# A change to a kernel

A Trainium2 kernel in raw Bass. Each change is traced through the code before it is run; then its result is given, and at the end why.

## The inputs

From the reference program:

~~~python
D_MODEL = 1024
BATCH = 1
SEQ = 512
DEPTH = 2
RMS_EPS = 1e-6
NEG_INF = -1e30
Q_BLOCK = 128
GLA_HEADS = 4
GLA_DK = 64
GLA_DV = 128
GLA_GATE_RANK = 16
GLA_TAU = 16.0
GLA_CHUNK = 64
DSA_HEADS = 4
DSA_HEAD_DIM = 64
IDX_HEADS = 8
IDX_DIM = 32
DSA_TOPK = 256
MLA_HEADS = 4
MLA_Q_RANK = 192
MLA_KV_RANK = 128
MLA_NOPE_DIM = 64
MLA_ROPE_DIM = 32
MLA_V_DIM = 64
MLA_QK_DIM = MLA_NOPE_DIM + MLA_ROPE_DIM
ROPE_THETA = 10000.0
D_FF = 4 * D_MODEL
GLA_WIDTH = GLA_HEADS * GLA_DV
DSA_WIDTH = DSA_HEADS * DSA_HEAD_DIM
MLA_WIDTH = MLA_HEADS * MLA_V_DIM
D_MIX = GLA_WIDTH + DSA_WIDTH + MLA_WIDTH
IN_SPLITS = (
    GLA_HEADS * GLA_DK,
    GLA_HEADS * GLA_DK,
    GLA_WIDTH,
    GLA_WIDTH,
    GLA_GATE_RANK,
    DSA_WIDTH,
    DSA_WIDTH,
    DSA_WIDTH,
    IDX_HEADS * IDX_DIM,
    IDX_DIM,
    IDX_HEADS,
    MLA_Q_RANK,
    MLA_KV_RANK,
    MLA_ROPE_DIM,
)
D_IN = sum(IN_SPLITS)
kernel_name = "hybrid_gla_dsa_mla_parallel_heads"
def setup_inputs(seed: int = 0) -> dict:
    key = jax.random.key(seed)
    ks = jax.random.split(key, 24)
    f32 = jnp.float32
    def dense(k, shape, fan_in, scale=1.0):
        return jax.random.normal(k, shape, f32) * (scale * fan_in ** -0.5)
    def gain(k, shape):
        return 1.0 + 0.02 * jax.random.normal(k, shape, f32)
    res_scale = (2 * DEPTH) ** -0.5
    return {
        "x": jax.random.normal(ks[0], (BATCH, SEQ, D_MODEL), f32),
        "attn_norm": gain(ks[1], (DEPTH, D_MODEL)),
        "w_in": dense(ks[2], (DEPTH, D_MODEL, D_IN), D_MODEL),
        "gla_gate_up": dense(ks[3], (DEPTH, GLA_GATE_RANK, GLA_HEADS * GLA_DK), GLA_GATE_RANK),
        "gla_gate_bias": 0.1 * jax.random.normal(ks[4], (DEPTH, GLA_HEADS * GLA_DK), f32),
        "gla_out_norm": gain(ks[5], (DEPTH, GLA_HEADS, GLA_DV)),
        "dsa_q_norm": gain(ks[6], (DEPTH, DSA_HEAD_DIM)),
        "dsa_k_norm": gain(ks[7], (DEPTH, DSA_HEAD_DIM)),
        "dsa_out_norm": gain(ks[8], (DEPTH, DSA_HEADS, DSA_HEAD_DIM)),
        "mla_q_latent_norm": gain(ks[9], (DEPTH, MLA_Q_RANK)),
        "mla_kv_latent_norm": gain(ks[10], (DEPTH, MLA_KV_RANK)),
        "mla_w_uq": dense(ks[11], (DEPTH, MLA_Q_RANK, MLA_HEADS * MLA_QK_DIM), MLA_Q_RANK),
        "mla_w_ukv": dense(ks[12], (DEPTH, MLA_KV_RANK, MLA_HEADS * (MLA_NOPE_DIM + MLA_V_DIM)), MLA_KV_RANK),
        "mla_q_norm": gain(ks[13], (DEPTH, MLA_QK_DIM)),
        "mla_k_norm": gain(ks[14], (DEPTH, MLA_QK_DIM)),
        "mla_out_norm": gain(ks[15], (DEPTH, MLA_HEADS, MLA_V_DIM)),
        "w_out": dense(ks[16], (DEPTH, D_MIX, D_MODEL), D_MIX, res_scale),
        "mlp_norm": gain(ks[17], (DEPTH, D_MODEL)),
        "w_up": dense(ks[18], (DEPTH, D_MODEL, D_FF), D_MODEL),
        "w_down": dense(ks[19], (DEPTH, D_FF, D_MODEL), D_FF, res_scale),
    }
def setup_inputs(seed=0):
    import zlib
    import numpy as np
    out = dict(_drawn_inputs(seed))
    spreads = {}
    factors = {'gla_gate_bias': 3.843,
     'gla_out_norm': 6.698,
     'dsa_q_norm': 6.673,
     'dsa_k_norm': 6.726,
     'dsa_out_norm': 6.32,
     'mla_q_latent_norm': 7.266,
     'mla_kv_latent_norm': 4.711,
     'mla_q_norm': 6.879,
     'mla_k_norm': 7.346,
     'mla_out_norm': 5.911,
     'mlp_norm': 3.119}
    for name, (base, spread) in spreads.items():
        noise = np.random.default_rng([zlib.crc32(name.encode()), seed]).standard_normal(out[name].shape)
        drawn = base * np.exp(spread * noise) if base else spread * noise
        out[name] = __import__('jax').numpy.asarray(drawn.astype(out[name].dtype))
    for name, factor in factors.items():
        out[name] = (out[name] * factor).astype(out[name].dtype)
    return out
~~~

## The kernel

This version passes the check below. Parts that the changes do not touch are left out, as marked.

~~~python
from contextlib import ExitStack
import numpy as np
import concourse.bass as bass
from concourse import mybir
F32 = mybir.dt.float32
F32R = mybir.dt.float32r
ALU = mybir.AluOpType
ACT = mybir.ActivationFunctionType
P = 128
T = 512
D = 1024
KB = D // P
TB = T // P
# ... lines 14 to 18 left out
GLA_H, GLA_DK, GLA_DV, RANK, TAU, CHUNK = 4, 64, 128, 16, 16.0, 64
H, DH = 4, 64
IDX_H, IDX_D = 8, 32
# ... lines 22 to 25 left out
QK = NOPE + ROPE
# ... lines 27 to 29 left out
GQ, GK, GV, GG, GLR, DQ, DK, DV, IQ, IK, IW, CQ, CKV, KR, D_IN = _C
UNITS = ["iq0", "iq1", "small", "dv", "dv", "dv", "cq", "ckv", "dq0", "dq1", "dk0", "dk1",
         "gq0", "gq1", "gk0", "gk1", "gg0", "gg1", "gg2", "gg3", "gv", "gv", "gv", "gv"]
# ... lines 33 to 39 left out
DVW = H * DH + IDX_H + RANK
DV_BLOCKS = [(0, 3), (3, 6), (6, 8)]
G_ATTN, G_MLP, G_BIAS, G_GLA, G_DQ, G_DK, G_DSA, G_QLAT, G_KVLAT, G_MQ, G_MK, G_MLA = (
# ... lines 43 to 59 left out
        self.sem = ctx.enter_context(nc.semaphore(name))
        self.per, self.start = per, start
    def at(self, layer, k):
        return self.sem, layer * self.per + (self.start + k + 1)
# ... lines 64 to 66 left out
USES = (
    [("iq0", 0), ("xstat", 6), ("iq1", 1), ("rcol", 7), ("small", 0),
     ("dv0", 4), ("dv1", 5), ("dv2", 6), ("dv3", 7), ("cq", 1), ("glr", 6)]
    + [(f"rel{i}", 2 + i % 2) for i in range(3 * IDX_H)]
    + [("ckv", 0), ("gz0", 4), ("gz1", 5), ("dq0", 1), ("cqst", 6), ("ckvst", 7)]
    + [("dq1", 0), ("dqst0", 2), ("mq0", 4), ("dk0", 1), ("mqst0", 6), ("mrot0", 7)]
    + [("dqst1", 3), ("mq1", 5), ("dk1", 0), ("mqst1", 6), ("mrot1", 7), ("dkst0", 2), ("mq2", 4)]
    + [("gq0", 1), ("mqst2", 6), ("mrot2", 7), ("dkst1", 3), ("mq3", 5)]
    + [("gq1", 0), ("mqst3", 6), ("mrot3", 7), ("krot", 2), ("mk0", 4)]
# ... lines 76 to 89 left out
class Banks:
# ... lines 91 to 101 left out
    def filled(self, l, name):
        b, _, k = self.place[name]
        return self.fill[b], l * self.fills[b] + (k + 1)
    def vacant(self, l, name):
        b, k, _ = self.place[name]
        return self.free[b], l * self.per[b] + (k + 1)
    def freed(self, l, name):
        b, k, _ = self.place[name]
        return self.free[b], l * self.per[b] + (k + 2)
    def on_fill(self, name):
        return self.fill[self.place[name][0]], 1
    def on_read(self, name):
        return self.free[self.place[name][0]], 1
NORMS = (["cqst", "ckvst", "dqst0", "mqst0", "dqst1", "mqst1", "dkst0", "mqst2", "dkst1", "mqst3"]
         + [f"mkst{h}" for h in range(H)] + [f"gst{h}" for h in range(GLA_H)]
# ... lines 117 to 123 stand in the diff
        slab = ctx.enter_context(nc.sbuf_tensor("slab", [P, 207 * 256], F32))
        del slab
        base = (base + 31) // 32 * 32
        cursor = [base]
        def place(name, shape, dt=F32, at=None):
            words = int(np.prod(shape[1:]))
            off = cursor[0] if at is None else at
            if at is None:
                cursor[0] += (4 * words + 31) // 32 * 32
                assert cursor[0] <= base + 207 * 1024, (name, cursor[0] - base)
            t = nc.alloc_sbuf_tensor_at(name, list(shape), dt, offset=off)
            return t, off
        x, _ = place("x", [P, KB, T])
        xgh, _ = place("xgh", [P, KB, T], F32R)
# ... lines 138 to 143 left out
        ke, ke0 = place("ke", [P, 2, TB, 256])
        gvt, _ = place("gvt", [P, TB, GLA_H * GLA_DV])
# ... lines 146 to 163 left out
        gg, _ = place("gg", [P, GLA_H, T])
        sel, _ = place("sel", [P, SEL_AT[4]])
        dvt, _ = place("dvt", [P, TB, DVW])
        pb, pb0 = place("pb", [P, 2, T])
# ... lines 168 to 173 left out
        tf, _ = place("tf", [P, 2, T])
# ... lines 175 to 178 left out
        ones, _ = place("ones", [P, P])
        rcol, _ = place("rcol", [P, TB])
# ... lines 181 to 193 left out
        def gain(c, lo=0, hi=P):
            return par[lo:hi, c:c + 1]
        B = Banks(ctx, nc)
        def S(name, per=1, start=0):
# ... lines 198 to 213 left out
        zeroed = S("zeroed", 6)
# ... lines 215 to 219 left out
        exp_ready = S("exp_ready", 2)
        nsq_ready = S("nsq_ready", N_NORM)
        nrs_ready = S("nrs_ready", N_NORM, start=1)
        nrs_used = S("nrs_used", N_NORM, start=2)
# ... lines 224 to 227 left out
        gexp_ready = S("gexp_ready", GLA_H)
# ... lines 229 to 244 left out
        act_chain = S("act_chain", ACT_LINKS)
        block = ctx.enter_context(nc.Block())
        def unit_done(l, u):
            if u >= N_IN:
                return B.filled(l, f"out{u - N_IN}")
            if UNITS[u] == "dv":
                return B.filled(l, "dv3") if u == 5 else token_spent.at(l, u - 3)
            if UNITS[u] == "gv":
                return B.filled(l, "gv3") if u == 23 else token_spent.at(l, u - 20 + 2)
            return B.filled(l, UNITS[u])
# ... lines 255 to 257 left out
        def norm_index(name):
            return NORMS.index(name)
# ... lines 260 to 274 left out
        def _(pool):
            pool.memset(ones[:], 1.0).then_inc(ones_ready.sem, 1)
            def sum_squares(l, half):
                for k in range(KB):
# ... lines 279 to 283 left out
                    else:
                        pool.wait_ge(*sq_summed.at(l, e - 1))
                        op = pool.tensor_tensor(lnb[:], lnb[:], sqb[:, k % 2], ALU.add)
                    op.then_inc(sq_summed.sem, 1)
            with pool.Fori(0, DEPTH) as l:
# ... lines 289 to 293 left out
                pool.memset(ikp[:], 0.0).then_inc(zeroed.sem, 1)
                pool.memset(dqp[:], 0.0).then_inc(zeroed.sem, 1)
                pool.memset(gqp[:], 0.0).then_inc(zeroed.sem, 1)
                pool.wait_ge(*lo_ready.at(l, POOL_LOW[0] + AHEAD - 1))
                for u in POOL_LOW:
# ... lines 299 to 301 left out
                    if u == 7:
                        pool.wait_ge(*B.filled(l, "rel23"))
                        alone(pool)
                        pool.memset(sct[:], 0.0).then_inc(zeroed.sem, 1)
                    if u == 19:
                        pool.wait_ge(*B.filled(l, "mv1"))
                        alone(pool)
                    if u in (19, 21):
                        pool.memset(ke[:, (u - 19) // 2], 0.0).then_inc(zeroed.sem, 1)
                sum_squares(l, 1)
                with pool.Fori(0, GROUPS) as g:
                    for d in range(KB):
                        pool.wait_ge(dn_freed[d % 2].sem, l * 16 + g * 4 + (d // 2 + 2))
                        pool.tensor_tensor(x[:, d], x[:, d], rsb[:, d % 2], ALU.add).then_inc(x_ready.sem, 1)
        @block.tensor
        def _(pe):
            def weights_ready(l, u):
                pe.wait_ge(*lo_ready.at(l, u))
            def n_block(k):
                return slice(k * P, (k + 1) * P)
# ... lines 322 to 336 left out
            def token_units(l, u0, blocks, width, stem):
                for i, (ka, kb) in enumerate(blocks):
# ... lines 339 to 341 left out
                    for tb in range(TB):
                        bank = B[f"{stem}{tb}"]
                        if i == 0:
                            pe.wait_ge(*B.vacant(l, f"{stem}{tb}"))
                        for k in range(ka, kb):
                            c = (k - ka) * width
                            r_h, r_l = wh[:, s, c:c + width], wl[:, s, c:c + width]
                            a_h = xgh[:, k, tb * P:(tb + 1) * P]
                            a_l = xgl[:, k, tb * P:(tb + 1) * P]
# ... lines 351 to 354 left out
                        if i == len(blocks) - 1 and tb < TB - 1:
                            m.then_inc(*B.on_fill(f"{stem}{tb}"))
# ... lines 357 to 360 left out
            def stat(l, name, lhsT, rhs, rows=P):
                pe.wait_ge(*nsq_ready.at(l, norm_index(name)))
                pe.wait_ge(*B.vacant(l, name))
                pe.matmul(B[name][0:rows, :], lhsT, rhs, start=True, stop=True).then_inc(*B.on_fill(name))
            def sq_of(name):
                return sqb[:, norm_index(name) % 2]
            pe.wait_ge(const_loaded, 16)
            pe.wait_ge(*ones_ready.at(0, 0))
            with pe.Fori(0, DEPTH) as l:
# ... lines 370 to 373 left out
                def total(name, half):
                    pe.wait_ge(*sq_summed.at(l, half * KB + KB - 1))
                    pe.wait_ge(*B.vacant(l, name))
                    pe.matmul(B[name][:], ones[:], lnb[:], start=True, stop=True).then_inc(*B.on_fill(name))
                def mla_q(h):
                    name = f"mq{h}"
                    pe.wait_ge(*nrs_used.at(l, 0))
# ... lines 381 to 386 left out
                def mla_q_rest(h):
                    stat(l, f"mqst{h}", ones[0:QK, 0:QK], sq_of(f"mqst{h}")[0:QK], QK)
# ... lines 389 to 391 left out
                    pe.matmul(B[f"mrot{h}"][64:QK], con[64:QK, C_ROT:C_ROT + ROPE], tf[64:QK, h % 2],
                              start=True, stop=True).then_inc(*B.on_fill(f"mrot{h}"))
                def mla_k(h):
                    name = f"mk{h}"
                    pe.wait_ge(*nrs_used.at(l, 1))
# ... lines 397 to 400 left out
                def mla_k_stat(h):
                    name = f"mkst{h}"
                    pe.wait_ge(*nsq_ready.at(l, norm_index(name)))
                    pe.wait_ge(*krsq_ready.at(l, 0))
                    pe.wait_ge(*B.vacant(l, name))
                    pe.matmul(B[name][0:QK], ones[0:NOPE, 0:QK], sq_of(name)[0:NOPE], start=True, stop=False)
                    pe.matmul(B[name][0:QK], ones[64:QK, 0:QK], cqn[64:QK, 1], start=False, stop=True)\
                        .then_inc(*B.on_fill(name))
                def mla_v(i):
                    name = f"mv{i}"
                    pe.wait_ge(*B.vacant(l, name))
                    vcols = par[:, W_UKV:N_PAR].rearrange("p (h c) -> p h c", h=H)[:, :, NOPE:NOPE + DH]
                    for j in range(2):
                        tb = 2 * i + j
                        m = pe.matmul(B[name][:, j * 256:(j + 1) * 256], ckvn[:, tb * P:(tb + 1) * P], vcols,
                                      start=True, stop=True)
                    m.then_inc(*B.on_fill(name))
                unit(0, before=x_part)
                total("xstat", 0)
                unit(1)
                pe.wait_ge(*rb_ready.at(l, 0))
                pe.wait_ge(*B.vacant(l, "rcol"))
                for tb in range(TB):
                    m = pe.transpose(B["rcol"][:, tb * P:(tb + 1) * P], rb[:, tb * P:(tb + 1) * P], ident)
                m.then_inc(*B.on_fill("rcol"))
# ... lines 426 to 431 stand in the diff
                    m = pe.transpose(B["glr"][0:RANK, tb * P:(tb + 1) * P],
                                     dvt[:, tb, DVW - RANK:DVW], ident)
                m.then_inc(*B.on_fill("glr"))
                pe.wait_ge(*B.freed(l, "iq1"))
                pe.wait_ge(*ik_ready.at(l, 3))
                for i, (qb, h) in enumerate(REL):
                    pe.wait_ge(*B.vacant(l, f"rel{i}"))
                    n = (qb + 1) * P
                    pe.matmul(B[f"rel{i}"][:, 0:n], iqT[:, h // 4, qb * P:(qb + 1) * P], ikp[:, h % 4, 0:n],
                              start=True, stop=True).then_inc(*B.on_fill(f"rel{i}"))
                unit(7)
                pe.wait_ge(*B.freed(l, "glr"))
                for pr in range(2):
                    pe.wait_ge(*B.vacant(l, f"gz{pr}"))
# ... lines 446 to 448 left out
                pe.wait_ge(*nsq_ready.at(l, 0))
                pe.wait_ge(*B.vacant(l, "cqst"))
                pe.matmul(B["cqst"][:], ones[:], sqb[:, 0], start=True, stop=False)
                pe.matmul(B["cqst"][:], ones[0:64, :], lnb[0:64], start=False, stop=True)\
                    .then_inc(*B.on_fill("cqst"))
                stat(l, "ckvst", ones[:], sq_of("ckvst"))
# ... lines 455 to 491 left out
                for pr in range(2):
                    pe.wait_ge(*kend_ready.at(l, pr))
                    pe.wait_ge(*B.vacant(l, f"ketr{pr}"))
                    for tb in range(TB):
                        m = pe.transpose(B[f"ketr{pr}"][:, tb * P:(tb + 1) * P],
                                         tf[:, pr, tb * P:(tb + 1) * P], ident)
                    m.then_inc(*B.on_fill(f"ketr{pr}"))
                unit(19)
                token_units(l, 20, [(0, 2), (2, 4), (4, 6), (6, 8)], GLA_H * GLA_DV, "gv")
                for tb in range(TB):
                    pe.wait_ge(*B.freed(l, f"gv{tb}"))
                pe.wait_ge(*B.freed(l, "ketr1"))
                for pr in range(2):
                    for half in range(2):
                        name = f"inc{pr}{half}"
                        pe.wait_ge(*B.vacant(l, name))
                        for c in range(4 * half, min(4 * half + 4, NCHUNK - 1)):
                            for hp in range(2):
                                h = 2 * pr + hp
                                m = pe.matmul(B[name][hp * 64:(hp + 1) * 64, (c % 4) * P:(c % 4 + 1) * P],
                                              ke[:, c % 2, c // 2, h * GLA_DK:(h + 1) * GLA_DK],
                                              gvt[:, c // 2, h * GLA_DV:(h + 1) * GLA_DV], start=True, stop=True)
                        m.then_inc(*B.on_fill(name))
                pe.wait_ge(*B.freed(l, "gq1"))
                pe.wait_ge(*B.freed(l, "gk1"))
                def gla_scores(h):
                    pe.wait_ge(*B.vacant(l, f"gs{h}"))
                    for tb in range(TB):
                        tk = slice(tb * P, (tb + 1) * P)
                        m = pe.matmul(B[f"gs{h}"][:, tk], kinv[:, h // 2, tk], gqp[:, h, tk], start=True, stop=True)
                    m.then_inc(*B.on_fill(f"gs{h}"))
                def gla_out(h):
                    name = f"go{h}"
                    pe.wait_ge(*B.vacant(l, name))
                    pe.wait_ge(*B.freed(l, f"gs{h}"))
                    if h == 0:
                        pe.wait_ge(*B.freed(l, "inc11"))
                    for tb in range(TB):
                        pe.matmul(B[name][:, tb * P:(tb + 1) * P], gvt[:, tb, h * GLA_DV:(h + 1) * GLA_DV],
                                  sct[:, h % 2, tb], start=True, stop=False)
                        for c in (2 * tb, 2 * tb + 1):
# ... lines 533 to 540 left out
                for h in range(GLA_H):
# ... lines 542 to 544 left out
                    if h >= 1:
                        stat(l, f"gst{h - 1}", ones[:], sq_of(f"gst{h - 1}"))
                stat(l, "gst3", ones[:], sq_of("gst3"))
# ... lines 548 to 566 left out
                def weigh(j):
# ... lines 568 to 572 left out
                    pe.wait_ge(*B.freed(l, f"pt{j}"))
                    v = vm if j < H * TB else dvt
# ... lines 575 to 579 left out
                pe.wait_ge(*nrs_used.at(l, norm_index("mkst3")))
                pe.wait_ge(*B.freed(l, "mv1"))
# ... lines 582 to 599 left out
                def mlp_unit(s, waits, src_h, src_l, filled, before=None):
# ... lines 601 to 608 left out
                    m.then_inc(filled.sem, 1)
# ... lines 610 to 633 left out
                pe.wait_ge(*B.freed(l, "out6"))
# ... lines 635 to 643 left out
        def _(act):
# ... lines 645 to 647 left out
            def split(s, loads):
                act.wait_ge(raw_loaded[s], 16 * loads)
                act.activation(wh[:, s], raw[:, s], ACT.Copy).then_inc(hi_ready.sem, 1)
# ... lines 651 to 653 left out
            with act.Fori(0, DEPTH) as l:
                links = [0]
                def link(ins):
                    links[0] += 1
                    ins.then_inc(act_chain.sem, 1)
                    act.wait_ge(*act_chain.at(l, links[0] - 1))
                def next_unit(u):
                    act.wait_ge(*unit_done(l, u))
                    split(u % 2, l * (N_UNIT // 2) + ((u + AHEAD) // 2 + 1))
                def gained(k, e, dst, g):
                    act.activation(dst[:, k], x[:, k], ACT.Copy, scale=gain(g + k)).then_inc(xh_ready.sem, 1)
                    if e >= 2:
                        act.wait_ge(*sq_summed.at(l, e - 2))
                    act.activation(sqb[:, k % 2], x[:, k], ACT.Square).then_inc(sq_ready.sem, 1)
                def square(name, src, rows=slice(0, P), wait=None):
# ... lines 669 to 674 stand in the diff
                    act.wait_ge(*nrs_ready.at(l, i - 1))
                    act.activation(lnb[0:rows], B[name][0:rows, :], ACT.Ln, scale=1.0 / n, bias=eps[0:rows])\
                        .then_inc(*B.on_read(name))
                    act.wait_ge(*B.freed(l, name))
                    act.wait_ge(*nrs_used.at(l, i - 2))
                    act.activation(rsb[0:rows, i % 2], lnb[0:rows], ACT.Exp, scale=-0.5).then_inc(nrs_ready.sem, 1)
                act.wait_ge(par_loaded, 16 * l + 16)
                for k in range(KB):
                    act.wait_ge(*x_ready.at(l, k - KB))
                    gained(k, k, xgh, G_ATTN)
                def tasks(u):
                    if u == 0:
                        act.wait_ge(*B.filled(l, "xstat"))
                        act.activation(rb[:], B["xstat"][:], ACT.Ln, scale=1.0 / D, bias=eps)\
                            .then_inc(*B.on_read("xstat"))
                        act.wait_ge(*B.freed(l, "xstat"))
                        act.activation(rb[:], rb[:], ACT.Exp, scale=-0.5).then_inc(rb_ready.sem, 1)
                    if u == 2:
                        act.wait_ge(*ik_ready.at(l, 0))
                        for j in (0, 1, 3):
                            act.activation(ikp[32 * j:32 * j + 32, j], ikp[64:96, 2], ACT.Copy)\
# ... lines 696 to 698 left out
                    if u == 6:
                        act.wait_ge(*B.filled(l, "glr"))
                        act.activation(glrs[:], B["glr"][0:RANK, :], ACT.Copy).then_inc(*B.on_read("glr"))
                        for i, (qb, h) in enumerate(REL):
                            n = (qb + 1) * P
                            act.wait_ge(*B.filled(l, f"rel{i}"))
                            if i >= 2:
                                act.wait_ge(*rel_used.at(l, i - 2))
                            act.activation(sqb[:, i % 2, 0:n], B[f"rel{i}"][:, 0:n], ACT.Relu)\
                                .then_inc(*B.on_read(f"rel{i}"))
                    if u == 7:
                        for pr in range(2):
                            act.wait_ge(*B.filled(l, f"gz{pr}"))
                            bias = gain(G_BIAS + pr)
                            act.activation(tf[:, pr], B[f"gz{pr}"][:], ACT.Identity, bias=bias)
                            act.activation(e2[:, pr], B[f"gz{pr}"][:], ACT.Abs, bias=bias)\
                                .then_inc(*B.on_read(f"gz{pr}"))
                            act.wait_ge(*B.freed(l, f"gz{pr}"))
                            link(act.activation(e2[:, pr], e2[:, pr], ACT.Exp, scale=-1.0))
                            act.activation(e2[:, pr], e2[:, pr], ACT.Ln, bias=ones[:, 0:1])\
                                .then_inc(gate_ready.sem, 1)
                        act.wait_ge(*rel_used.at(l, 3 * IDX_H - 1))
                        act.wait_ge(*B.freed(l, "cq"))
                        act.activation(lnb[0:64], cqn[0:64, 1], ACT.Square)
                        square("cqst", cqn[:, 0])
                        square("ckvst", ckvn[:], wait=B.freed(l, "ckv"))
                    if u == 8:
                        for pr in range(2):
                            act.wait_ge(*decay_ready.at(l, pr))
                            act.activation(e1[:, pr], tf[:, pr], ACT.Exp, scale=1.0 / TAU)
                            act.activation(e2[:, pr], tf[:, pr], ACT.Exp, scale=-1.0 / TAU)\
                                .then_inc(exp_ready.sem, 1)
                        factor("cqst", Q_RANK)
# ... lines 732 to 753 stand in the diff
                        square("mkst0", B["mk0"][0:NOPE, :], slice(0, NOPE), wait=B.filled(l, "mk0"))
                    if 14 <= u <= 17:
                        if u < 17:
                            h = u - 13
                            square(f"mkst{h}", B[f"mk{h}"][0:NOPE, :], slice(0, NOPE), wait=B.filled(l, f"mk{h}"))
                        factor(f"mkst{u - 14}", QK, QK)
                    if u in (17, 18):
                        i = u - 17
                        act.wait_ge(*B.filled(l, f"mv{i}"))
                        act.activation(vm[:, 2 * i:2 * i + 2], B[f"mv{i}"][:].rearrange("p (t c) -> p t c", t=2), ACT.Copy)\
                            .then_inc(*B.on_read(f"mv{i}"))
                    if 16 <= u <= 19:
                        h = u - 16
                        act.wait_ge(*B.freed(l, f"gg{h}"))
                        if h == 0:
# ... lines 769 to 775 stand in the diff
                def mix_high(j, k):
                    act.wait_ge(*mixf_ready.at(l, j))
                    act.activation(xgh[:, k], tf[:, j % 2], ACT.Copy).then_inc(mixh_ready.sem, 1)
                for h in range(GLA_H):
                    square(f"gst{h}", B[f"go{h}"][:], wait=B.filled(l, f"go{h}"))
                    if h >= 1:
                        factor(f"gst{h - 1}", GLA_DV)
                        mix_high(h - 1, h - 1)
                factor("gst3", GLA_DV)
                mix_high(3, 3)
                def exponentials(j):
                    n = (j % TB + 1) * P
                    scale = (QK if j < H * TB else DH) ** -0.5
                    act.wait_ge(*lg_ready.at(l, j))
                    act.activation(pba[:, j % PLANES, 0:n], pba[:, j % PLANES, 0:n], ACT.Exp, scale=scale,
                                   bias=nb[:, j:j + 1], accum_out=rsum[:, j:j + 1]).then_inc(p_ready.sem, 1)
                def turned(j):
                    n = (j % TB + 1) * P
                    act.wait_ge(*B.filled(l, f"pt{j}"))
                    if j >= PLANES:
                        act.wait_ge(*weighed.at(l, j - PLANES))
                    act.activation(ptba[:, j % PLANES, 0:n], B[f"pt{j}"][:, 0:n], ACT.Copy)\
                        .then_inc(*B.on_read(f"pt{j}"))
                def out_square(b):
                    square(f"aost{b}", B[f"ao{b}"][:], wait=weighed.at(l, PAIR * (b + 1) - 1))
# ... lines 801 to 815 left out
                for d in range(KB):
                    next_unit(N_IN + d)
                    act.wait_ge(*B.freed(l, f"out{d}"))
                    gained(d, KB + d, xmh, G_MLP)
                with act.Fori(0, GROUPS) as g:
                    with act.Fori(0, 4) as p:
                        for s in range(2):
                            act.wait_ge(up_filled[s].sem, l * 16 + g * 4 + p + 1)
                            act.wait_ge(hl_ready.sem, l * 32 + g * 8 + p * 2 + (s + 1))
                            act.activation(tf[:, s], B.t[s][:], ACT.Relu).then_inc(up_freed[s].sem, 1)
                            act.wait_ge(up_freed[s].sem, l * 16 + g * 4 + p + 2)
                            act.activation(hh[:, p * 2 + s], tf[:, s], ACT.Square).then_inc(hh_ready.sem, 1)
# ... lines 828 to 833 left out
        def _(vec):
            for sem in (lo_ready, xl_ready, nrs_ready, nrs_used, weighed, hl_ready, *up_freed, *dn_freed):
                vec.sem_inc(sem.sem, sem.start)
            for freed in B.free:
                vec.sem_inc(freed, 1)
# ... lines 839 to 846 left out
            with vec.Fori(0, DEPTH) as l:
                links = [0]
                def link(ins):
                    links[0] += 1
                    ins.then_inc(vec_chain.sem, 1)
                    vec.wait_ge(*vec_chain.at(l, links[0] - 1))
# ... lines 853 to 855 left out
                def gained_low(k, e, dst_h, dst_l, g):
                    vec.wait_ge(*xh_ready.at(l, e))
                    vec.scalar_tensor_tensor(dst_l[:, k], x[:, k], gain(g + k), dst_h[:, k],
                                             ALU.mult, ALU.subtract).then_inc(xl_ready.sem, 1)
                def evacuate(name, dst, rows=slice(0, P), factor=None):
                    vec.wait_ge(*B.filled(l, name))
                    f = rb[rows] if factor is None else factor
                    vec.tensor_tensor(dst, B[name][rows, :], f, ALU.mult).then_inc(*B.on_read(name))
                def select_step(i):
# ... lines 865 to 867 left out
                    link(vec.max(top, scores_of(qb)))
                    alone(vec)
                    link(vec.match_replace(scores_of(qb), top, scores_of(qb), TAKEN))
                def use_factor(name):
                    vec.wait_ge(*nrs_ready.at(l, norm_index(name)))
                    return rsb[:, norm_index(name) % 2]
                vec.wait_ge(par_loaded, 16 * l + 16)
                for k in range(KB):
                    gained_low(k, k, xgh, xgl, G_ATTN)
                vec.wait_ge(*rb_ready.at(l, 0))
                def dsa_queries(pr):
                    f = use_factor(f"dqst{pr}")
                    if pr == 0:
                        vec.wait_ge(*zeroed.at(l, 1))
                    for hp in range(2):
                        r = slice(64 * hp, 64 * hp + 64)
                        op = vec.scalar_tensor_tensor(dqp[r, 2 * pr + hp], dqr[r, pr], gain(G_DQ, r.start, r.stop),
                                                      f[r], ALU.mult, ALU.mult)
                    op.then_inc(nrs_used.sem, 1)
                def dsa_keys(pr):
                    f = use_factor(f"dkst{pr}")
# ... lines 889 to 899 stand in the diff
                    vec.wait_ge(*B.filled(l, f"mrot{h}"))
                    vec.wait_ge(*qg_ready.at(l, h))
                    after(vec.tensor_tensor(tf[64:QK, h % 2], B[f"mrot{h}"][64:QK, :], sin, ALU.mult),
                          B.on_read(f"mrot{h}")[0], B.freed(l, f"mrot{h}")[1])
                    link(vec.tensor_tensor(tf[64:QK, h % 2], tf[64:QK, h % 2], qT[64:QK, h], ALU.add))
                    f = use_factor(f"mqst{h}")
                    after(vec.tensor_tensor(qT[0:QK, h], tf[0:QK, h % 2], f[0:QK], ALU.mult),
                          nrs_used.sem, nrs_used.at(l, norm_index(f"mqst{h}"))[1])
                def mla_keys(h):
                    f = use_factor(f"mkst{h}")
                    vec.scalar_tensor_tensor(kT[0:NOPE, h], B[f"mk{h}"][0:NOPE, :], gain(G_MK, 0, NOPE), f[0:NOPE],
                                             ALU.mult, ALU.mult).then_inc(*B.on_read(f"mk{h}"))
# ... lines 912 to 918 stand in the diff
                    if u == 0:
                        evacuate("iq0", iqT[:, 0])
                    if u == 1:
                        evacuate("iq1", iqT[:, 1])
                    if u == 2:
                        vec.wait_ge(*B.filled(l, "small"))
                        link(vec.tensor_tensor(cqn[0:64, 1], B["small"][0:64, :], rb[0:64], ALU.mult))
                        vec.wait_ge(*zeroed.at(l, 0))
                        vec.tensor_tensor(ikp[64:96, 2], B["small"][64:96, :], rb[64:96], ALU.mult)\
                            .then_inc(ik_ready.sem, 1)
                        vec.tensor_tensor(kT[64:QK, 0], B["small"][96:P, :], rb[96:P], ALU.mult)\
                            .then_inc(*B.on_read("small"))
                        vec.wait_ge(*B.freed(l, "small"))
                        vec.tensor_scalar(kT[64:QK, 2], kT[64:QK, 0], gain(G_MK, 64, QK), None, ALU.mult)\
                            .then_inc(kr_ready.sem, 1)
                        vec.wait_ge(*kr_ready.at(l, 0))
                        vec.tensor_tensor(kT[64:QK, 3], kT[64:QK, 2], cos, ALU.mult).then_inc(krg_ready.sem, 1)
                        vec.wait_ge(*B.filled(l, "rcol"))
                        vec.tensor_copy(rcol[:].unsqueeze(2),
                                        B["rcol"][:].rearrange("p (t c) -> p t c", t=TB)[:, :, 0:1])\
# ... lines 939 to 945 stand in the diff
                        vec.wait_ge(*B.freed(l, "dv1"))
                        vec.wait_ge(*B.freed(l, "dv2"))
                        vec.wait_ge(*B.freed(l, "dv3"))
                        link(vec.tensor_scalar(iws[:], dvt[:, 1:4, H * DH:H * DH + IDX_H],
                                               float(IDX_H * IDX_D) ** -0.5, None, ALU.mult))
                    if u == 6:
                        evacuate("cq", cqn[:, 0])
                        for i, (qb, h) in enumerate(REL):
                            n = (qb + 1) * P
                            dst = scores_of(qb)
                            vec.wait_ge(*B.freed(l, f"rel{i}"))
                            after(vec.scalar_tensor_tensor(dst, sqb[:, i % 2, 0:n], iws[:, qb - 1, h:h + 1],
                                                           causal(qb) if h == 0 else dst, ALU.mult, ALU.add),
                                  rel_used.sem, rel_used.at(l, i)[1])
                    if u == 7:
                        evacuate("ckv", ckvn[:])
                        for pr in range(2):
                            vec.wait_ge(*gate_ready.at(l, pr))
                            link(vec.scalar_tensor_tensor(e1[:, pr], tf[:, pr], 0.0, e2[:, pr],
                                                          ALU.min, ALU.subtract))
                            vec.tensor_tensor_scan(tf[:, pr], con[:, C_SCAN:C_SCAN + T], e1[:, pr], 0.0,
                                                   ALU.mult, ALU.add).then_inc(decay_ready.sem, 1)
                    if u in (8, 9):
                        evacuate(f"dq{u - 8}", dqr[:, u - 8])
                    if u == 8:
                        f = use_factor("cqst")
                        vec.scalar_tensor_tensor(cqn[:, 0], cqn[:, 0], gain(G_QLAT), f, ALU.mult, ALU.mult)
                        vec.scalar_tensor_tensor(cqn[0:64, 1], cqn[0:64, 1], gain(G_QLAT + 1, 0, 64), f[0:64],
                                                 ALU.mult, ALU.mult).then_inc(nrs_used.sem, 1)
                        f = use_factor("ckvst")
                        vec.scalar_tensor_tensor(ckvn[:], ckvn[:], gain(G_KVLAT), f, ALU.mult, ALU.mult)\
                            .then_inc(nrs_used.sem, 1)
# ... lines 978 to 990 left out
                    if u in (12, 13):
                        pr = u - 12
                        vec.wait_ge(*exp_ready.at(l, pr))
                        vec.wait_ge(*zeroed.at(l, 2))
                        link(vec.scalar_tensor_tensor(kinv[:, pr], rb[:], GLA_DK ** -0.5, e1[:, pr],
                                                      ALU.mult, ALU.mult))
                        vec.wait_ge(*B.filled(l, f"gq{pr}"))
                        vec.tensor_tensor(gqp[0:64, 2 * pr], B[f"gq{pr}"][0:64, :], kinv[0:64, pr], ALU.mult)
                        vec.tensor_tensor(gqp[64:P, 2 * pr + 1], B[f"gq{pr}"][64:P, :], kinv[64:P, pr], ALU.mult)\
                            .then_inc(*B.on_read(f"gq{pr}"))
# ... lines 1001 to 1004 left out
                    if u == 13:
                        mla_queries(3)
                        vec.wait_ge(*B.filled(l, "krot"))
                        vec.wait_ge(*krg_ready.at(l, 0))
                        after(vec.tensor_tensor(kT[64:QK, 0], B["krot"][64:QK, :], sin, ALU.mult),
                              B.on_read("krot")[0], B.freed(l, "krot")[1])
                        link(vec.tensor_tensor(kT[64:QK, 3], kT[64:QK, 3], kT[64:QK, 0], ALU.add))
                    if u in (14, 15):
                        pr = u - 14
                        link(vec.tensor_tensor(e2[:, pr], e2[:, pr], rb[:], ALU.mult))
                        vec.wait_ge(*B.filled(l, f"gk{pr}"))
                        vec.tensor_tensor(kinv[:, pr], B[f"gk{pr}"][:], e2[:, pr], ALU.mult)\
                            .then_inc(*B.on_read(f"gk{pr}"))
                        vec.wait_ge(*B.freed(l, f"gk{pr}"))
                        dec = e1[:, pr].rearrange("p (c t) -> p c t", t=CHUNK)[:, :, CHUNK - 1:CHUNK]
                        vec.tensor_tensor(tf[:, pr].rearrange("p (c t) -> p c t", t=CHUNK),
                                          kinv[:, pr].rearrange("p (c t) -> p c t", t=CHUNK),
                                          dec.to_broadcast([P, NCHUNK, CHUNK]), ALU.mult)\
                            .then_inc(kend_ready.sem, 1)
                    if 14 <= u <= 17:
                        mla_keys(u - 14)
                    if 16 <= u <= 19:
# ... lines 1027 to 1042 stand in the diff
                steps = 3 * (TOPK // 8)
                per_slot = {u: 4 for u in range(7, 19)}
                done = 0
                for u in range(N_IN):
                    if u not in POOL_LOW:
                        low_part(u % 2, hi_ready.at(l, u + AHEAD))
                    tasks(u)
                    for i in range(done, done + per_slot.get(u, 0)):
                        select_step(i)
                    done += per_slot.get(u, 0)
                assert done == steps
                for qb in (1, 2, 3):
                    link(vec.tensor_scalar(scores_of(qb), scores_of(qb), TAKEN * 0.5, NEG, ALU.is_gt, ALU.mult))
                vec.wait_ge(*zeroed.at(l, 3))
                for pr in range(2):
                    for c in range(NCHUNK - 1):
                        name = f"inc{pr}{c // 4}"
                        inc = B[name][:, (c % 4) * P:(c % 4 + 1) * P]
                        if c % 4 == 0:
                            vec.wait_ge(*B.filled(l, name))
# ... lines 1063 to 1065 left out
                        else:
                            op = vec.scalar_tensor_tensor(st[:, c + 1, pr], st[:, c, pr],
                                                          e1[:, pr, c * CHUNK + CHUNK - 1:c * CHUNK + CHUNK], inc,
                                                          ALU.mult, ALU.add)
                        if last:
                            op.then_inc(*B.on_read(name))
                            vec.wait_ge(*B.freed(l, name))
                        else:
                            link(op)
                def masked_scores(h):
                    vec.wait_ge(*B.filled(l, f"gs{h}"))
                    if h >= 2:
                        vec.wait_ge(*B.filled(l, f"go{h - 2}"))
                    src = B[f"gs{h}"][:].rearrange("p (t c) -> p t c", t=TB)
                    for hp in range(2):
                        r = slice(64 * hp, 64 * hp + 64)
                        m = con[r, C_GM:C_GM + CHUNK].unsqueeze(1).to_broadcast([64, TB, CHUNK])
                        op = vec.tensor_tensor(sct[r, h % 2, :, r], src[r, :, r], m, ALU.mult)
                    op.then_inc(*B.on_read(f"gs{h}"))
                def mix(j, name, bank, g, gate=None):
                    f = use_factor(name)
                    op = vec.scalar_tensor_tensor(tf[:, j % 2], B[bank][:], gain(g), f, ALU.mult, ALU.mult)
                    op.then_inc(*B.on_read(bank))
                    vec.wait_ge(*B.freed(l, bank))
                    if gate is None:
                        vec.sem_inc(mixf_ready.sem, 1)
                    else:
                        vec.tensor_tensor(tf[:, j % 2], tf[:, j % 2], gg[:, gate], ALU.mult)\
                            .then_inc(mixf_ready.sem, 1)
                    vec.sem_inc(nrs_used.sem, 1)
                def mix_low(j):
                    vec.wait_ge(*mixh_ready.at(l, j))
                    vec.tensor_tensor(xgl[:, MIXED[j]], tf[:, j % 2], xgh[:, MIXED[j]], ALU.subtract)\
# ... lines 1099 to 1106 left out
                def mask_max(j):
                    qb = j % TB
                    n = (qb + 1) * P
                    scale = (QK if j < H * TB else DH) ** -0.5
                    mask = scores_of(qb) if j >= H * TB and qb >= 1 else causal(qb)
                    vec.wait_ge(*B.filled(l, f"lg{j}"))
                    if j >= PLANES:
                        vec.wait_ge(*B.filled(l, f"pt{j - PLANES}"))
                    alone(vec)
                    vec.tensor_tensor_reduce(pba[:, j % PLANES, 0:n], B[f"lg{j}"][:, 0:n], mask, 1.0, -3.4e38,
                                             ALU.add, ALU.max, mx[:, j:j + 1]).then_inc(*B.on_read(f"lg{j}"))
                    vec.wait_ge(*B.freed(l, f"lg{j}"))
                    vec.tensor_scalar(nb[:, j:j + 1], mx[:, j:j + 1], -scale, None, ALU.mult)\
                        .then_inc(lg_ready.sem, 1)
                def normalise(j):
                    n = (j % TB + 1) * P
                    vec.wait_ge(*p_ready.at(l, j))
                    link(vec.reciprocal(rinv[:, j:j + 1], rsum[:, j:j + 1]))
# ... lines 1125 to 1143 left out
                for d in range(KB):
                    low_part(d % 2, hi_ready.at(l, N_IN + d + AHEAD))
                    vec.wait_ge(*B.filled(l, f"out{d}"))
                    vec.tensor_tensor(x[:, d], x[:, d], B[f"out{d}"][:], ALU.add).then_inc(*B.on_read(f"out{d}"))
                    gained_low(d, KB + d, xmh, xml, G_MLP)
                def hidden_group(g):
                    with vec.Fori(0, 4) as p:
                        for s in range(2):
                            vec.wait_ge(hh_ready.sem, l * 32 + g * 8 + p * 2 + (s + 1))
                            vec.tensor_tensor(sqb[:, s], tf[:, s], tf[:, s], ALU.mult).then_inc(hid_ready.sem, 1)
# ... lines 1154 to 1167 left out
                vec.wait_ge(*B.filled(l, "mstat"))
                vec.tensor_scalar(rb[:], B["mstat"][:], 1.0 / D, EPS, ALU.mult, ALU.add).then_inc(*B.on_read("mstat"))
                vec.wait_ge(*B.freed(l, "mstat"))
# ... lines 1171 to 1179 left out
def weight_stream(w_in, w_out, w_up, w_down):
    cols = {"iq": IQ, "dq": DQ, "dk": DK, "gq": GQ, "gk": GK, "gg": GG}
# ... lines 1182 to 1185 left out
    for l in range(DEPTH):
        n = l * N_UNIT
        token = 0
        for u, name in enumerate(UNITS):
# ... lines 1190 to 1196 left out
            elif name == "dv":
                a, b = DV_BLOCKS[u - 3]
                rows, c = (a * P, b * P), np.r_[DV:DV + H * DH, IW:IW + IDX_H, GLR:GLR + RANK]
            elif name == "gv":
                rows, c = (2 * (u - 20) * P, 2 * (u - 19) * P), np.r_[GV:GV + GLA_H * GLA_DV]
            else:
                c0 = cols[name[:2]] + P * int(name[2:])
# ... lines 1204 to 1216 left out
def parameter_blocks(a):
    par = np.zeros((DEPTH, P, N_PAR), a["attn_norm"].dtype)
    for l in range(DEPTH):
# ... lines 1220 to 1230 left out
        q[0:QK, G_MQ] = a["mla_q_norm"][l]
# ... lines 1232 to 1274 left out
~~~

## The check

Each version is built for the chip and then run in the instruction-level simulator with its race detector on. The run must end, and the outputs must be finite and agree with the reference within bounds. A version can fail by a data race, a semaphore race, a deadlock, NaN or inf, wrong values, a read of memory that it has not written, or a refusal by the build. The simulator fills memory that was never written with NaN and refuses most reads of bytes that still belong to an earlier tile. The race detector takes semaphore waits and drains, with what follows from them, as order. Queue order serves between TensorE's matmuls and transposes, except in the row-tile case below; on another engine it does not order a compute instruction's write after an earlier compute instruction's read, whatever the distance. It also counts as data races, when nothing orders them, two engines on one PSUM bank and 32-partition quadrant, reads included; two matmuls from different row tiles of one tiling mode into one bank and quadrant; and two Pool instructions in which different Q7 cores both read or both write the same 16 partitions, the cores being counted from each operand's start partition. A wait on an engine's compute instruction covers its earlier compute instructions. Most reads of SBUF or PSUM bytes last written under another tensor's name are refused, padding included.

## Change 1, to the kernel above

~~~diff
--- before.py
+++ after.py
@@ -117,7 +117,7 @@
          + [f"aost{b}" for b in range(4)])
 N_NORM = len(NORMS)
 VEC_LINKS = 400
-ACT_LINKS = 2
+ACT_LINKS = 6
 def build_trunk(nc, x_in, stream, params, consts, out):
     with ExitStack() as ctx:
         base = nc.sbuf_base if isinstance(nc.sbuf_base, int) else nc.sbuf_base()
@@ -426,6 +426,7 @@
                 unit(2)
                 token_units(l, 3, DV_BLOCKS, DVW, "dv")
                 unit(6)
+                pe.wait_ge(*B.freed(l, "dv1"))
                 pe.wait_ge(*B.freed(l, "dv3"))
                 pe.wait_ge(*B.vacant(l, "glr"))
                 for tb in range(TB):
@@ -669,6 +670,14 @@
                     if wait is not None:
                         act.wait_ge(*wait)
                     act.activation(sqb[rows, norm_index(name) % 2], src, ACT.Square).then_inc(nsq_ready.sem, 1)
+                def query_square(h):
+                    square(f"mqst{h}", B[f"mq{h}"][0:QK, :], slice(0, QK), wait=B.filled(l, f"mq{h}"))
+                    if h == 0:
+                        act.wait_ge(*exp_ready.at(l, 1))
+                    if h >= 2:
+                        act.wait_ge(*nrs_used.at(l, norm_index(f"mqst{h - 2}")))
+                    act.activation(tf[0:QK, h % 2], B[f"mq{h}"][0:QK, :], ACT.Copy, scale=gain(G_MQ, 0, QK))\
+                        .then_inc(*B.on_read(f"mq{h}"))
                 def factor(name, n, rows=P):
                     i = norm_index(name)
                     act.wait_ge(*B.filled(l, name))
@@ -732,22 +741,22 @@
                         factor("ckvst", KV_RANK)
                         square("dqst0", dqr[:, 0], wait=B.freed(l, "dq0"))
                     if u == 9:
-                        square("mqst0", B["mq0"][0:QK, :], slice(0, QK), wait=B.filled(l, "mq0"))
+                        query_square(0)
                         factor("dqst0", DH)
                         square("dqst1", dqr[:, 1], wait=B.freed(l, "dq1"))
                     if u == 10:
                         factor("mqst0", QK, QK)
-                        square("mqst1", B["mq1"][0:QK, :], slice(0, QK), wait=B.filled(l, "mq1"))
+                        query_square(1)
                         factor("dqst1", DH)
                         square("dkst0", dkn[:, 0], wait=B.freed(l, "dk0"))
                     if u == 11:
                         factor("mqst1", QK, QK)
-                        square("mqst2", B["mq2"][0:QK, :], slice(0, QK), wait=B.filled(l, "mq2"))
+                        query_square(2)
                         factor("dkst0", DH)
                         square("dkst1", dkn[:, 1], wait=B.freed(l, "dk1"))
                     if u == 12:
                         factor("mqst2", QK, QK)
-                        square("mqst3", B["mq3"][0:QK, :], slice(0, QK), wait=B.filled(l, "mq3"))
+                        query_square(3)
                         factor("dkst1", DH)
                     if u == 13:
                         factor("mqst3", QK, QK)
@@ -769,7 +778,28 @@
                             act.wait_ge(*nrs_used.at(l, norm_index("dqst1")))
                         if h >= 2:
                             act.wait_ge(*gg_ready.at(l, h - 2))
-                        act.activation(pb[:, h % 2], gg[:, h], ACT.Exp, scale=-1.0).then_inc(gexp_ready.sem, 1)
+                        link(act.activation(pb[:, h % 2], gg[:, h], ACT.Exp, scale=-1.0))
+                        act.activation(pb[:, h % 2], pb[:, h % 2], ACT.Identity, bias=ones[:, 0:1])\
+                            .then_inc(gexp_ready.sem, 1)
+                    if u == 5:
+                        for tb in range(2):
+                            act.wait_ge(*B.filled(l, f"dv{tb}"))
+                            act.wait_ge(*B.freed(l, "rcol"))
+                            act.activation(dvt[:, tb], B[f"dv{tb}"][:, 0:DVW], ACT.Copy, scale=rcol[:, tb:tb + 1])\
+                                .then_inc(*B.on_read(f"dv{tb}"))
+                    if u == 22:
+                        act.wait_ge(*zeroed.at(l, 5))
+                        for pr in range(2):
+                            act.wait_ge(*B.filled(l, f"ketr{pr}"))
+                            src = B[f"ketr{pr}"][:].rearrange("p (t c) -> p t c", t=TB)
+                            cols = slice(pr * P, (pr + 1) * P)
+                            act.activation(ke[0:64, 0, :, cols], src[0:64], ACT.Copy)
+                            act.activation(ke[64:P, 1, :, cols], src[64:P], ACT.Copy).then_inc(*B.on_read(f"ketr{pr}"))
+                    if u == 23:
+                        for tb in range(2):
+                            act.wait_ge(*B.filled(l, f"gv{tb}"))
+                            act.activation(gvt[:, tb], B[f"gv{tb}"][:], ACT.Copy, scale=rcol[:, tb:tb + 1])\
+                                .then_inc(*B.on_read(f"gv{tb}"))
                 for u in range(N_IN):
                     next_unit(u)
                     tasks(u)
@@ -889,11 +919,6 @@
                     vec.scalar_tensor_tensor(dkn[:, pr], dkn[:, pr], gain(G_DK), f, ALU.mult, ALU.mult)\
                         .then_inc(nrs_used.sem, 1)
                 def mla_gain(h):
-                    if h == 0:
-                        vec.wait_ge(*exp_ready.at(l, 1))
-                    vec.wait_ge(*nsq_ready.at(l, norm_index(f"mqst{h}")))
-                    vec.tensor_scalar(tf[0:QK, h % 2], B[f"mq{h}"][0:QK, :], gain(G_MQ, 0, QK), None, ALU.mult)\
-                        .then_inc(*B.on_read(f"mq{h}"))
                     vec.wait_ge(*B.freed(l, f"mq{h}"))
                     vec.tensor_tensor(qT[64:QK, h], tf[64:QK, h % 2], cos, ALU.mult).then_inc(qg_ready.sem, 1)
                 def mla_queries(h):
@@ -912,7 +937,6 @@
                     vec.tensor_tensor(kT[64:QK, h], kT[64:QK, 3], f[64:QK], ALU.mult).then_inc(nrs_used.sem, 1)
                 def silu(h):
                     vec.wait_ge(*gexp_ready.at(l, h))
-                    link(vec.tensor_scalar(pb[:, h % 2], pb[:, h % 2], 1.0, None, ALU.add))
                     link(vec.reciprocal(pb[:, h % 2], pb[:, h % 2]))
                     vec.tensor_tensor(gg[:, h], gg[:, h], pb[:, h % 2], ALU.mult).then_inc(gg_ready.sem, 1)
                 def tasks(u):
@@ -939,7 +963,7 @@
                             .then_inc(*B.on_read("rcol"))
                         vec.wait_ge(*B.freed(l, "rcol"))
                     if u == 5:
-                        for tb in range(TB):
+                        for tb in range(2, TB):
                             vec.wait_ge(*B.filled(l, f"dv{tb}"))
                             vec.tensor_scalar(dvt[:, tb], B[f"dv{tb}"][:, 0:DVW], rcol[:, tb:tb + 1], None, ALU.mult)\
                                 .then_inc(*B.on_read(f"dv{tb}"))
@@ -1027,16 +1051,8 @@
                         evacuate(f"gg{u - 16}", gg[:, u - 16])
                     if 17 <= u <= 20:
                         silu(u - 17)
-                    if u == 22:
-                        vec.wait_ge(*zeroed.at(l, 5))
-                        for pr in range(2):
-                            vec.wait_ge(*B.filled(l, f"ketr{pr}"))
-                            src = B[f"ketr{pr}"][:].rearrange("p (t c) -> p t c", t=TB)
-                            cols = slice(pr * P, (pr + 1) * P)
-                            link(vec.tensor_copy(ke[0:64, 0, :, cols], src[0:64]))
-                            vec.tensor_copy(ke[64:P, 1, :, cols], src[64:P]).then_inc(*B.on_read(f"ketr{pr}"))
                     if u == 23:
-                        for tb in range(TB):
+                        for tb in range(2, TB):
                             vec.wait_ge(*B.filled(l, f"gv{tb}"))
                             vec.tensor_scalar(gvt[:, tb], B[f"gv{tb}"][:], rcol[:, tb:tb + 1], None, ALU.mult)\
                                 .then_inc(*B.on_read(f"gv{tb}"))
~~~

### Trace

1. Hunks in order.
- `ACT_LINKS` 2 → 6, the period of `act_chain`.
- PE gains `pe.wait_ge(*B.freed(l, "dv1"))` ahead of the `glr` transposes.
- ACT gains `query_square(h)`: a Square of `mq{h}` into `sqb`, then a Copy with a gain scale into `tf[0:QK, h % 2]`, releasing the bank. It is called at u = 9 to 12.
- ACT adds 1 to `pb` after Exp, with one `link` per head.
- ACT at u == 5 writes `dvt[:, 0:2]`. At u == 22 it writes `ke` from `ketr0/1`, and at u == 23 it writes `gvt[:, 0:2]`.
- Vector loses the gain multiply and its two waits, the `+1`, the `ke` copies with `zeroed.at(l, 5)`, and tb 0 and 1 of `dv` and `gv`.

2. Link counts. ACT links twice at u == 7 (pr 0, 1) and once each at u = 16 to 19, which makes 6. `at(l, links-1)` gives 6l + links: 3 at h = 0 in layer 0, 6 at h = 3, and 7 for the first link of layer 1. The period matches. Vector loses 4 + 2 = 6 links per layer against `VEC_LINKS = 400`, and any levelling line lies in omitted code. The printed links are far below 400: two per select step, about 30 single ones, and one per `normalise`. The base therefore could not have filled 400 exactly and must already level the counter. A fixed literal in that omitted code is unseen.

3. `dvt` readers. Does each one see planes 0 and 1? `glr` transposes all four planes. `freed dv1` is raised by ACT's second copy and covers its first; `freed dv3` is Vector's and covers dv2. Vector's `iws` reads planes 1:4 after waiting on dv1, dv2 and dv3. The later PE read of `dvt` as values follows the PE waits.

4. `rcol` on ACT. `B.freed(l, "rcol")` is raised by Vector's `tensor_copy` into `rcol`, so the scale operand is written. Could layer 1 overwrite it under ACT's u == 23 read? Vector first waits `xh_ready` of layer 1, which ACT raises after that read. Overwriting `dvt` in layer 1 follows `filled dv0`, and PE issues that after all of layer 0's matmuls.

5. Banks at u == 5: dv0 is 4, dv1 is 5, dv2 is 6, dv3 is 7. ACT reads 4 and 5 while Vector reads 6 and 7, so no bank is shared. Each name still gets one `on_read`, so the `free` counts hold. `gz0` in bank 4 waits for vacancy, now raised by ACT. The increments on one `free` semaphore stay ordered through fill and vacancy.

6. `query_square(0)`. ACT itself read `tf[:, 0]` and `tf[:, 1]` in the u == 8 exponentials. Is the overwrite ordered? ACT order alone would not do it, but `act.wait_ge(*exp_ready.at(l, 1))` waits on the second exponential pair, and for h == 1 the same earlier wait serves. Vector's scan that wrote `tf` was already awaited through `decay_ready`.

7. `query_square(2)`. Plane 0 was last used by `mla_queries(0)`, whose final `qT` multiply raises `nrs_used` for `mqst0`. PE's `mrot0` read precedes it through `filled mrot0`. NORMS gives mqst0 = 3, mqst1 = 5, mqst2 = 7, mqst3 = 9. The target is N_NORM·l + 2 + 3 + 1. Can this wait create a cycle? `factor("mqst1")`, called just before it, already waits `nrs_used.at(l, 3)`. For h == 3, `factor("mqst2")` already waits index 5. Neither new wait asks for anything the earlier one did not.

8. Waits removed from `mla_gain`. `exp_ready` and `nsq_ready` are replaced by `B.freed(l, f"mq{h}")`, raised by the ACT Copy that follows both. Vector's cosine product and the later `qT[0:QK]` product therefore see ACT's `tf`. The PE read of `tf` for `mrot` has its waits in omitted lines; whether those name `qg_ready` or `freed mq`, both now follow the Copy. At u == 14 Vector overwrites all 128 rows of plane 0. Rows 96 to 127 were last read by ACT's exponentials, which `freed mq0` covers.

9. Who leaned on Vector's old `freed mq`? `mq2` and `mk0` take bank 4 by vacancy, and PE's operands `cqn` and `ckvn` have their own `nrs_used` waits. Nothing printed needs Vector progress from that semaphore.

10. `pb`. Exp, `link`, then Identity with bias `ones[:, 0:1]`: the in-place read follows its own write through `act_chain`, and `gexp_ready` fires on the second. Vector's reciprocal waits for it. The next use of a plane waits `gg_ready.at(l, h - 2)`. The bias column already served at u == 7. The Trainium skill's ScalarE page gives func(scale·in + bias), hence 1 + exp(−g).

11. `ke` on ACT. `zeroed` in order is ikp, dqp, gqp, sct, ke0, ke1, so `at(l, 5)` waits for both memsets. Deadlock? Pool at 21 should need `hi_ready` of unit 23, which ACT raises in `next_unit(21)`, before `tasks(22)`; Pool's exact wait is omitted. `ketr` is filled before unit 19, from `tf` of u 14 and 15. The two writes touch partitions 0-63 of plane 0 and 64-127 of plane 1, which are disjoint, so the removed link is not missed. Shapes are [64, 4, 128] on both sides.

12. Does the later `ketr` release stall `gv`? The bank rows are omitted. Vector's old release sat in its tasks(22), and ACT's now follows `next_unit(22)`, which needs unit 22 spent. If `gv` wanted a `ketr` bank at unit 20, this would hang. In the old order Vector's `low_part` for unit 20, unless Pool owned it, already needed unit 20 spent before tasks(22). Vector's old wait on `zeroed.at(l, 5)` also needed Pool at 21, so sharing appears excluded.

13. PE before `inc`: it waits freed `gv0` to `gv3` and `ketr1`. gv0 and gv1 come from ACT, gv2 and gv3 from Vector. ACT's ketr1 release covers ketr0. Vector's gv3 release covers its silu and `kinv` work, which the old `ketr1` also covered.

14. Vector's loss of `zeroed.at(l, 5)`. It keeps `zeroed.at(l, 3)` for `sct`. Any later Vector use of bytes shared with `ke` comes after `inc` or `lg` fills, which follow PE's wait on ACT's release.

15. Legality: ScalarE reads PSUM, and Copy with a [P, 1] scale already occurs in `gained`. Row ranges start at 0 or 64. No SBUF is added.

16. Weighing: no fault is found. The riskiest new access is ACT's write of `tf` over planes shared with Vector and PE, closed by `exp_ready.at(l, 1)` and `nrs_used` of `mqst{h-2}`. The residual doubt is the omitted bank table and Pool list. The forecast is a pass.

Verdict before the run: it passes the check (chance of passing: 87 in 100).

### Result

The version passed the check.

## Why change 1 passed

A near version failed with a data race:

~~~text
RaceCondition: Single-core race (core 0)
READ(dvt_79) without proper synchronization with prior op WRITE(dvt_79) which is Activation instruction #32, but this READ is only synchronized with Activation instructions through #31.
Prior Instruction I-2871 : ACT Activation wait:S[bank7_freed]>=R[Activation_tmp_2864] out=[dt.float32@dvt_79_set:[[1120, 128], [1, 280]]] in=[dt.float32@bank4_set:[[512, 128], [1, 280]], 0, dt.float32@rcol_93_set:[[4, 128], [1, 1]], 0] func=ActivationFunctionType.Copy  update:S[bank4_freed]++1
[cut]
~~~

From that version to this one:

~~~diff
--- before.py
+++ after.py
@@ -427,4 +427,5 @@
                 token_units(l, 3, DV_BLOCKS, DVW, "dv")
                 unit(6)
+                pe.wait_ge(*B.freed(l, "dv1"))
                 pe.wait_ge(*B.freed(l, "dv3"))
                 pe.wait_ge(*B.vacant(l, "glr"))
~~~

The easiest place to break was `dvt`, now filled by two engines. At `u == 5` ACT writes planes 0 and 1 and Vector writes planes 2 and 3, while PE's `glr` transposes read all four.

`pe.wait_ge(*B.freed(l, "dv3"))` is met by Vector's release and says nothing about ACT's `dvt` copies, which Vector has not waited for. The `glr` vacancy is on bank 6, released after dv2, also by Vector. The added `pe.wait_ge(*B.freed(l, "dv1"))` is met by ACT's second copy. By the check's rule, a wait on an engine's compute instruction covers its earlier compute instructions, so the dv0 copy is covered too.

The near version lacked only that line. Its message names an Activation write of `dvt`, 280 elements wide, from bank4, which is dv0, updating `bank4_freed`. The reader was ordered only through Activation #31, while this write is #32. The reader is likely the `glr` transpose at tb 0, as the message is cut. In the earlier kernel Vector wrote all four planes, so the dv3 wait alone covered them.

The deciding rule is stated by the check and shown by the message: a read must be ordered, by waits or drains and what follows from them, after the writes of each engine that wrote the bytes. The skill's overview agrees that engines synchronize only through semaphores.

On a chip. No chip run of this version is shown, and a pass in the simulator leaves that open.

The trace in hindsight. The forecast was right. Step 3 decided it: "`freed dv1` is raised by ACT's second copy and covers its first; `freed dv3` is Vector's and covers dv2." The near version's race confirms that this line is needed. Step 16 instead ranked the `tf` writes as riskiest; the `nrs_used` waits it cites there are already implied by the `factor` calls, as step 7 found. Steps 2, 8, 11, 12 and 14 rest partly on left-out lines: the link levelling, PE's wait before `mrot`, Pool's waits, the bank table and the shared bytes. The pass settles for the simulator that `ketr` release causes no hang and that those orders hold.

To carry over. When part of a buffer's writes moves to another engine, check that every reader on a third engine waits for both writers; a wait on the last tile's release covers only the engine that raises it and what that engine had itself waited for.
